# A change to a kernel

A Trainium2 kernel in Tile. Each change is traced through the code before it is run; then its result is given, and at the end why.

## The inputs

From the reference program:

~~~python
D_MODEL = 1024
BATCH = 1
SEQ = 512
DEPTH = 2
CHUNK = 64
N_META = 16
N_HEADS_A = 8
HEAD_DIM = 64
D_A = N_HEADS_A * HEAD_DIM
N_IDX_HEADS = 8
IDX_DIM = HEAD_DIM
TOPK_MAX = 256
POOL_WINDOWS = (2, 4, 8, 16)
N_POOL_GROUPS = len(POOL_WINDOWS)
D_B = D_MODEL // 2
POOL_GROUP_DIM = D_B // N_POOL_GROUPS
Q_BLOCK = 128
ROPE_THETA = 10000.0
EPS = 1e-6
NEG_INF = -1e30
IN_WIDTHS = (D_A, HEAD_DIM, HEAD_DIM, D_A, D_B, D_B, N_IDX_HEADS * IDX_DIM, IDX_DIM, N_IDX_HEADS, 2 * D_MODEL)
D_IN = sum(IN_WIDTHS)
kernel_name = 'hybrid_dsa_pool_gated_block'
_drawn_inputs = setup_inputs
def setup_inputs(seed: int = 0) -> dict:
    key = jax.random.key(seed)
    ks = jax.random.split(key, 12)
    def nrm(k, shape, scale):
        return scale * jax.random.normal(k, shape, jnp.float32)
    return {
        'x': nrm(ks[0], (BATCH, SEQ, D_MODEL), 1.0),
        'meta_tokens': nrm(ks[1], (N_META, D_MODEL), 1.0),
        'norm_gain': 1.0 + nrm(ks[2], (DEPTH, D_MODEL), 0.05),
        'w_in': nrm(ks[3], (DEPTH, D_MODEL, D_IN), D_MODEL ** -0.5),
        'q_norm_gain': 1.0 + nrm(ks[4], (DEPTH, HEAD_DIM), 0.05),
        'k_norm_gain': 1.0 + nrm(ks[5], (DEPTH, HEAD_DIM), 0.05),
        'pool_w': nrm(ks[6], (DEPTH, N_POOL_GROUPS, POOL_GROUP_DIM, POOL_GROUP_DIM), POOL_GROUP_DIM ** -0.5),
        'pool_b': nrm(ks[7], (DEPTH, D_B), 0.02),
        'pool_scale': 1.0 + nrm(ks[8], (DEPTH, D_B), 0.1),
        'w_branch_a': nrm(ks[9], (DEPTH, D_A, D_MODEL), D_A ** -0.5),
        'w_branch_b': nrm(ks[10], (DEPTH, D_B, D_MODEL), D_B ** -0.5),
        'w_out': nrm(ks[11], (DEPTH, D_MODEL, D_MODEL), D_MODEL ** -0.5),
    }
def setup_inputs(seed=0):
    import zlib
    import numpy as np
    out = dict(_drawn_inputs(seed))
    spreads = {}
    factors = {'q_norm_gain': 8.0, 'k_norm_gain': 8.0, 'pool_b': 6.016}
    for name, (base, spread) in spreads.items():
        noise = np.random.default_rng([zlib.crc32(name.encode()), seed]).standard_normal(out[name].shape)
        drawn = base * np.exp(spread * noise) if base else spread * noise
        out[name] = jnp.asarray(drawn.astype(out[name].dtype))
    for name, factor in factors.items():
        out[name] = (out[name] * factor).astype(out[name].dtype)
    return out
~~~

## The kernel

This version passes the check below. Parts that the changes do not touch are left out, as marked.

~~~python
from collections import deque
from contextlib import ExitStack, nullcontext
import concourse.bass as bass
import concourse.tile as tile
from concourse import mybir
from concourse._compat import with_exitstack
F32 = mybir.dt.float32
F32R = mybir.dt.float32r
AF = mybir.ActivationFunctionType
OP = mybir.AluOpType
AX = mybir.AxisListType
D = 1024
KT = D // 128
T = 528
# ... lines 15 to 22 left out
HB = 272
NCOL = 968
LB = 6
R_ATT = (1.4, 1.1)
FULL = 0.88
CAP = 1.5
W0 = 3
LAG0 = 2
LAG1 = 2
LAG2 = 3
# ... lines 33 to 42 stand in the diff
class Metered:
    def __init__(self, engine, cost):
        self.engine, self.cost, self.us = engine, cost, 0.0
    def __getattr__(self, name):
        fn = getattr(self.engine, name)
        def call(*a, **k):
            self.us += self.cost(name, *a)
            return fn(*a, **k)
        return call
def cols(ap):
# ... lines 53 to 56 left out
def pe_cost(name, out, a, b):
    if name == "transpose":
        return 0.056 if a.dtype == F32R else 0.107
    n = cols(b)
# ... lines 61 to 63 left out
def dve_cost(name, out, a=None, *rest):
    if name == "memset":
        return 0.1
    n = max(cols(out), cols(a))
    return 0.1 + n * (0.00052 if name in ("tensor_copy", "tensor_scalar") else 0.00104)
@with_exitstack
def tile_block(ctx: ExitStack, tc: tile.TileContext, x, meta, w_in, pool_w, w_a, w_b, w_out, rows, hgain, c_tab, out):
    nc = tc.nc
    act, gp = nc.scalar, nc.gpsimd
    pe, dve = Metered(nc.tensor, pe_cost), Metered(nc.vector, dve_cost)
    one = ctx.enter_context(tc.tile_pool(name="one", bufs=1))
    wpool = ctx.enter_context(tc.tile_pool(name="wpool", bufs=2))
    tmp = ctx.enter_context(tc.tile_pool(name="tmp", bufs=2))
    psum = ctx.enter_context(tc.tile_pool(name="psum", bufs=4, space=bass.MemoryType.PSUM))
    ctx.enter_context(tc.manual_schedule(engines={mybir.EngineType.PE, mybir.EngineType.DVE}))
    def f(ap):
        return ap.bitcast(F32)
    BANKS = {"d": 3, "a": 4, "v": 1}
    def bank(tag, dt=F32):
        return psum.tile([128, 512], dt, tag=tag, name=tag, bufs=BANKS[tag])
# ... lines 84 to 97 stand in the diff
    raws, ready = {}, {}
    def w_load():
        c = W["load"]
        if c >= len(chunks):
            return
        W["load"] += 1
        kt = chunks[c][0][0].shape[1]
        cols = 2048 // kt
        raws[c] = []
        for s in range(2):
            r = wpool.tile([128, kt // 2, cols], F32, tag="raw", name="raw", bufs=3)
            for src, o in chunks[c]:
# ... lines 110 to 115 stand in the diff
            return
# ... lines 117 to 131 stand in the diff
        def second():
# ... lines 133 to 141 stand in the diff
        W["use"] += 1
        if ahead:
            w_prep_enqueue()
        return ready.pop(c)
    pend = deque()
    fill = deque()
    count = [0]
    rate = [1]
    def later(fn, n=2):
        pend.append((count[0] + n, fn))
    def pump(n=1):
        for _ in range(n):
            while fill:
# ... lines 155 to 157 left out
                except StopIteration:
                    fill.popleft()
    credit = [0.0]
    sel = deque()
    spare, seen = [0.0], [0.0, 0.0]
    def half_done():
        credit[0] += rate[0] / 2
        n = int(credit[0])
        credit[0] -= n
        pump(n)
    def group_done():
        count[0] += 1
        due = [p for p in pend if p[0] <= count[0]]
        for p in due:
# ... lines 172 to 179 stand in the diff
        seen[0], seen[1] = pe.us, dve.us
        while spare[0] > 0 and sel:
            before = dve.us
            try:
                next(sel[0])
            except StopIteration:
                sel.popleft()
            spare[0] -= dve.us - before
        seen[1] = dve.us
    def flush():
        while pend:
            pend.popleft()[1]()
    def drain():
        while fill:
            pump()
    warm = one.tile([128, 1], F32, name="warm")
    ones = one.tile([128, 1], F32, name="ones")
    dve.memset(ones, 1.0)
    act.activation(warm, ones, AF.Exp)
    idle = tmp.tile([128, 544], F32R, tag="L", name="idle", bufs=LB)
    gp.memset(f(idle), 0.0)
    gp.tensor_copy(idle[:, :512], f(idle[:, :512]))
    def spin(n):
        ps = bank("d")
        for _ in range(n):
            pe.matmul(ps[:, :512], idle[:, :128], idle[:, :512], start=True, stop=True)
    spin(W0)
    consts = one.tile([128, NCOL], F32, name="consts")
    par = one.tile([32, 128], F32, name="par")
    gains = one.tile([128, 2, 2, 64], F32, name="gains")
    xt = one.tile([128, 4, D], F32, tag="C", name="xt")
    mt = one.tile([16, D], F32, tag="Alo", name="mt")
    dma = nc.sync.dma_start
    dma(consts[:, :128], c_tab[:, :128])
    dma(mt, meta)
    dma(par, rows)
    dma(xt[:, 0, :], x[0, 0:128, :])
    dma(xt[:, 1, :], x[0, 128:256, :])
    w_load()
    for t in range(2, 4):
        dma(xt[:, t, :], x[0, t * 128:(t + 1) * 128, :])
    dma(consts[:, 128:], c_tab[:, 128:])
    dma(gains, bass.AP(tensor=hgain.tensor, offset=hgain.offset, ap=[[0, 128], [128, 2], [64, 2], [1, 64]]))
    w_load()
    ident = consts[:, 0:128]
    rect = consts[:, 128:192].rearrange("p (g c) -> p g c", g=4)
    repl = consts[:16, 192:320]
    hmask = consts[:, 320:328]
    ctab = consts[:, 328:648].rearrange("p (t d) -> p t d", t=5)
    stab = consts[:, 648:968].rearrange("p (t d) -> p t d", t=5)
    identr = one.tile([128, 128], F32R, name="identr")
    act.copy(identr, ident)
    mhalf = one.tile([128, 1], F32, name="mhalf")
# ... lines 233 to 239 stand in the diff
    VM = one.tile([16, 64], F32, name="VM")
    wab = one.tile([128, 4, NH], F32, name="wab")
    wsg = one.tile([128, 4, NH], F32, name="wsg")
    Cq = one.tile([128, 5, 64], F32, name="Cq")
    Sq = one.tile([128, 5, 64], F32, name="Sq")
    Ck = one.tile([128, 5, 64], F32, name="Ck")
    Sk = one.tile([128, 5, 64], F32, name="Sk")
    BV = one.tile([128, 4, 2, 64], F32, name="BV")
    def small(n, name):
        return tmp.tile([128, n], F32, tag=f"sm{n}", name=name, bufs=6)
    def sheet(n, name):
        if n > HB:
            return tmp.tile([128, 544], F32, tag="L", name=name, bufs=LB)
        return tmp.tile([128, HB], F32, tag="tt", name=name, bufs=6)
    def tables(l):
        gk = tmp.tile([128, 64], F32, tag="gk", name="gk", bufs=1)
        gp.tensor_scalar(gk, gains[:, 1, l], -0.125, None, op0=OP.mult)
# ... lines 257 to 261 left out
        s4 = stab.rearrange("p t (a d) -> p t a d", a=2)
        for tab, g, w in ((Ck, gk, Sk), (Cq, gq, Sq)):
            gp.tensor_tensor(tab, ctab, bc(g), op=OP.mult)
            gp.tensor_tensor(w.rearrange("p t (a d) -> p t a d", a=2), s4, sw(g), op=OP.mult)
    def inv_rms(o, i):
        if i is not None:
            gp.tensor_scalar(o, i, EPS, None, op0=OP.add)
        gp.tensor_tensor(o, o, mhalf[:o.shape[0], :1].to_broadcast(list(o.shape)), op=OP.pow)
    hhi = one.tile([128, KT, T], F32R, name="hhi")
    hlo = one.tile([128, KT, T], F32R, name="hlo")
    H = hhi, hlo
    def norm_half(l, hf, rstd, lag=1, pool=(1, 3, 5, 7)):
        a, n = (0, HB) if hf == 0 else (HB, T - HB)
        rb = bank("a")
        for t in ((0, 1, 2) if hf == 0 else (3, 4)):
            s, m = TOK[t]
            pe.transpose(rb[:, s - a:s - a + m], rstd[:m, t:t + 1].to_broadcast([m, 128]), ident[:m, :m])
        ts_ = {}
# ... lines 280 to 286 stand in the diff
                j = k - lag
                t = ts_.pop(j)
                (gp if j in pool else dve).tensor_sub(hlo[:, j, a:a + n], t[:, :n], f(hhi[:, j, a:a + n]))
        return end.ins
    def tok_group(t, w, e=256):
        s, m = TOK[t]
# ... lines 293 to 303 stand in the diff
        pss = [bank("v"), bank("d"), bank("d")]
        first, last_ = range(KT // 2), range(KT // 2, KT)
        for a, b, ks in ((hi, w[0], first), (lo, w[0], first), (hi, w[0], last_), (lo, w[0], last_),
                         (hi, w[1], range(KT))):
            if a is hi and ks is last_:
                mid()
# ... lines 310 to 316 stand in the diff
        ps = bank("d")
        c = slice(mt_ * 128, (mt_ + 1) * 128)
        steps = [(w[0], r, k) for k in range(kt) for r in rhs] + [(w[1], rhs[0], k) for k in range(kt)]
        if late:
# ... lines 321 to 327 stand in the diff
    def swapped(ap, h):
        return ap.rearrange("p (h a d) -> p h a d", h=h, a=2)[:, :, ::-1, :]
    def kv_post(l, t, ps):
        s, m = TOK[t]
        p2 = ps[:m, :256].rearrange("p (g c) -> p g c", g=2)[:, :, 0:64]
        sq = tmp.tile([128, 64], F32, tag="tt", name="sq", bufs=6)
        ss = small(1, "ss")
        act.activation(sq[:m], ps[:m, 0:64], AF.Square, scale=HD ** -0.5, accum_out=ss[:m])
        rk = small(1, "rk")
        inv_rms(rk[:m], ss[:m])
        t1 = tmp.tile([128, HB], F32, tag="tt", name="t1", bufs=6)
        t2 = tmp.tile([128, HB], F32, tag="tt", name="t2", bufs=6)
        v1 = t1[:m, :128].rearrange("p (g d) -> p g d", g=2)
        for g, (C, S) in enumerate(((Ck, Sk), (ctab, stab))):
            dve.tensor_tensor(v1[:, g], p2[:, g], C[:m, t], op=OP.mult)
            dve.tensor_tensor(t2[:m, 64 * g:64 * g + 64].rearrange("p (a d) -> p a d", a=2),
                              p2[:, g].rearrange("p (a d) -> p a d", a=2)[:, ::-1, :],
                              S[:m, t].rearrange("p (a d) -> p a d", a=2), op=OP.mult)
        if t:
            act.activation(V[:, t - 1, :], ps[:, 64:128], AF.Copy, scale=0.5)
            act.activation(wab[:, t - 1], ps[:, 192:200], AF.Abs, scale=IDX_SCALE)
            act.activation(wsg[:, t - 1], ps[:, 192:200], AF.Sign, scale=-1.0 if t == 1 else 1.0)
        else:
            act.activation(VM, ps[:m, 64:128], AF.Copy, scale=0.5)
            def meta_values():
                rp = bank("a")
                pe.matmul(rp[:, :64], repl, VM, start=True, stop=True)
                for h in range(NH):
                    dve.tensor_scalar(BV[:, h // 2, h % 2, :], rp[:, :64], hmask[:, h:h + 1], None, op0=OP.mult)
            later(meta_values, 3)
        gp.tensor_tensor(t1[:m, :128], t1[:m, :128], t2[:m, :128], op=OP.add)
        ks = tmp.tile([128, 4, 128], F32R, tag="P", name="ks", bufs=3)
        k4 = ks[:m].rearrange("p (g a) (b d) -> p g a b d", g=2, b=2)
        b1 = v1[:, :, None, :].to_broadcast([m, 2, 2, 64])
        def second():
            dve.tensor_scalar(t1[:m, :64], t1[:m, :64], rk[:m], None, op0=OP.mult)
            act.copy(k4[:, :, 0], b1)
        def third():
            dve.tensor_sub(k4[:, :, 1], b1, f(k4[:, :, 0]))
        def trans():
            tp = bank("a", F32R)
            for j in range(4):
                pe.transpose(tp[:, j * 128:j * 128 + m], ks[:m, j, :], identr[:m, :m])
            t4 = f(tp).rearrange("p (g j c) -> p g j c", g=2, j=2)
            act.copy(KK[:, :, s:s + m], t4[:, 0, :, :m])
            act.copy(KI[0][:, :, s:s + m], t4[:, 1, :, :m])
# ... lines 374 to 376 left out
    def q_post(t, ps, normed, dst):
        s, m = TOK[t]
        p3 = ps[:m, :256].rearrange("p (h d) -> p h d", h=4)
        t1 = tmp.tile([128, HB], F32, tag="tt", name="t1", bufs=6)
        t2 = tmp.tile([128, HB], F32, tag="tt", name="t2", bufs=6)
        v1 = t1[:m, :256].rearrange("p (h d) -> p h d", h=4)
        C, S = (Cq[:m, t], Sq[:m, t]) if normed else (ctab[:m, t], stab[:m, t])
# ... lines 384 to 395 left out
            qs = tmp.tile([128, 544], F32R, tag="L", name="qs", bufs=LB)[:, :512].rearrange("p (h c) -> p h c", h=4)
# ... lines 397 to 404 left out
        def trans():
            tp = bank("a", F32R)
# ... lines 407 to 413 left out
    def index_steps(i, g, qS):
        n = NK[i]
        for hh in range(4):
            h = 4 * g + hh
            r = tmp.tile([128, 544], F32, tag="L", name="r", bufs=LB)
            for o, w in KPARTS[i]:
# ... lines 420 to 423 left out
                act.activation(r[:, n - 1::-1] if i == 0 else r[:, o:o + e], ps[:, :e], AF.Relu,
                               scale=wab[:, i, h:h + 1])
# ... lines 426 to 457 left out
    QS = {}
    SIL = {}
    split_q = []
    def attention(ensure):
# ... lines 462 to 476 left out
        def soft(u):
# ... lines 478 to 480 left out
            L = {}
            for hh, pi, o, w, ps in st[u]:
                if pi == 0:
                    L[hh] = tmp.tile([128, 544], F32, tag="L", name="lt", bufs=LB)
# ... lines 485 to 492 left out
        def scale(u):
            i, j = divmod(u, 4)
            n = NK[i]
            L, sm = st[u]
# ... lines 497 to 502 left out
        def turn(u):
            i = u // 4
            L = st[u]
            pts = []
            for b0 in range(1, i + 2, 2):
                bs = [b for b in (b0, b0 + 1) if b <= i + 1]
                tp = bank("a")
# ... lines 510 to 526 left out
        def meta_turn(i):
            tp = bank("a")
# ... lines 529 to 536 left out
        def gated(i):
            s = TOK[i + 1][0]
            dst = SIL["a"][:, :, s:s + 128]
            dve.tensor_tensor(dst, pvs[i].rearrange("p (a c) -> p a c", a=4), dst, op=OP.mult)
            split_q.append((s, 128))
        for u in range(-1, 17):
            if u + 1 < 16:
                logits(u + 1)
            if 0 <= u < 16:
                scale(u)
# ... lines 547 to 560 left out
    def meta_attn(qm):
        ps = bank("a")
# ... lines 563 to 567 left out
        lt = tmp.tile([128, 544], F32, tag="L", name="lt", bufs=LB)
        dve.tensor_reduce(mn, ps[:, :16], axis=AX.X, op=OP.min)
        act.activation(lt[:, :16], ps[:, :16], AF.Exp, scale=-1.0, bias=mn, accum_out=sm)
# ... lines 571 to 573 left out
        dve.tensor_scalar(lt[:, :16], lt[:, :16], rs, None, op0=OP.mult)
        yield
        tp = bank("a")
        pe.transpose(tp[:16, :128], lt[:, :16], ident)
        pt = tmp.tile([128, 4, 2, 16], F32, tag="P", name="pt", bufs=3)
        act.copy(pt[:16], tp[:16, :128].rearrange("p (a b c) -> p a b c", a=4, b=2))
        yield
        pv = bank("v")
        for p in range(2):
            pe.matmul(pv[64 * p:64 * p + 64, :64], VM, pt[:16, :, p, :], start=True, stop=True)
        yield
        dst = SIL["a"][:, :, 0:16]
# ... lines 586 to 591 stand in the diff
    junk = one.tile([128, D], F32, tag="Ahi", name="junk")
    def x_half(hf, after=None):
        a, n = (0, HB) if hf == 0 else (HB, T - HB)
        ts_ = (0, 1, 2) if hf == 0 else (3, 4)
        for t in ts_:
            s, m = TOK[t]
            src = mt if t == 0 else xt[:, t - 1, :]
            with tc.issue_after(after) if after else nullcontext():
                act.activation(junk[:m], src, AF.Square, scale=D ** -0.5, accum_out=ss0[:m, t:t + 1])
        for c in (slice(0, 2), slice(2, 3)) if hf == 0 else (slice(3, 5),):
            inv_rms(rstd[:, c], ss0[:, c])
        for t in ts_:
            s, m = TOK[t]
            src = mt if t == 0 else xt[:, t - 1, :]
            kk = KT if t == 0 else 4
            for k0 in range(0, KT, kk):
                tp = bank("v" if t == 0 else "a")
                for k in range(kk):
# ... lines 610 to 616 stand in the diff
    dve.tensor_scalar(psc, parT[:, 24:32], 0.5, None, op0=OP.mult)
    x_half(0)
    w_prep_enqueue(gp)
    flush_prep()
    halved = norm_half(0, 0, rstd, LAG0, ())
    def second_x():
        x_half(1, halved)
        tables(0)
    hooks = {0: second_x, 1: lambda: norm_half(0, 1, rstd, LAG1)}
    for l in range(2):
        full = [(0, 0, HB, 0), (1, HB, T - HB, 0)]
        halves = full if l == 0 else [(1, 16, T - 16, 0)]
        wk = chunk()
        KI[0] = one.tile([128, 2, T], F32R, tag="C", name="KI")
        rate[0] = R_IDX
        def index_queries(t, g, w):
            qi = tmp.tile([128, 4, 128], F32R, tag="B", name="qi", bufs=9)
            ps = tok_group(t, w)
            later(lambda: q_post(t, ps, False, qi), 1)
            later(lambda: fill.append(index_steps(t - 1, g, qi)), FI)
        pss = tok_trio(wk, hooks[0])
        flush_prep()
        w = chunk(ahead=False)
        for t in range(3):
            later(lambda t=t, ps=pss[t]: kv_post(l, t, ps), 1)
        group_done()
        hooks[1]()
        for what, t in (("q", 1), ("q", 2), ("k", 3), ("k", 4), ("q", 3), ("q", 4)):
            if what == "k":
                ps = tok_group(t, wk, KV)
                later(lambda t=t, ps=ps: kv_post(l, t, ps), 1)
            else:
                index_queries(t, 0, w)
            group_done()
            if (what, t) == ("k", 4):
                w_prep_enqueue()
        w = chunk()
        for t in range(1, 5):
            index_queries(t, 1, w)
            group_done()
        if l == 0:
            qm = one.tile([128, NH, 16], F32R, name="qm")
        def queries(g):
            w = chunk()
            for t in range(0 if l == 0 else 1, 5):
                if t == 0:
                    dst = qm[:, 4 * g:4 * g + 4, :]
                else:
                    dst = QS[t - 1, g] = tmp.tile([128, 4, 128], F32R, tag="B", name="qq", bufs=9)
# ... lines 666 to 671 stand in the diff
            for mi in range(2):
                j = 2 * c + mi
                for hf, a, n, o in halves:
                    ps = dense(w, mi, a, n)
                    th = sheet(n, "th")
                    act.activation(th[:, :n], ps[:, :n], AF.Tanh, scale=0.5)
                    later(lambda th=th, ps=ps, j=j, a=a, n=n: dve.scalar_tensor_tensor(
                        sb[:, j, a:a + n], th[:, :n], 1.0, ps[:, :n], op0=OP.add, op1=OP.mult), 1)
                    group_done()
        pw = one.tile([128, 4, 128], F32, tag="pw", name="pw")
        nc.sync.dma_start(pw, pool_w[l].rearrange("g c d -> c g d"))
        mhi = one.tile([128, 4, T], F32R, tag="Ahi", name="mhi")
        mlo = one.tile([128, 4, T], F32R, tag="Alo", name="mlo")
        def finish(j, u, cur):
            dve.scalar_tensor_tensor(cur[:, 16:544], cur[:, 16:544], 1.0 / (2 << j), u[:, 16:544], op0=OP.mult,
                                     op1=OP.subtract)
        def mix(j, u, pj, l=l, pw=pw, sb=sb, mhi=mhi, mlo=mlo, halves=halves):
            b = parT[:, 16 + 4 * l + j:17 + 4 * l + j]
            s = psc[:, 4 * l + j:4 * l + j + 1]
            pss = []
            for hf, a, n, o in halves:
                ps = bank("a")
                pe.matmul(ps[:, :n], pw[:, j, :], pj[:, 16 + a:16 + a + n], start=True, stop=True)
                pss.append(ps)
            def second():
                for (hf, a, n, o), ps in zip(halves, pss):
                    d = sb[:, j, a:a + n]
                    dve.scalar_tensor_tensor(d, ps[:, :n], b, d, op0=OP.add, op1=OP.mult)
                    act.activation(mhi[:, j, a:a + n], d, AF.Copy, scale=s)
            def third():
                for hf, a, n, o in halves:
                    dve.scalar_tensor_tensor(mlo[:, j, a:a + n], sb[:, j, a:a + n], s, f(mhi[:, j, a:a + n]),
                                             op0=OP.mult, op1=OP.subtract)
            later(second, 1)
            later(third, 2)
        drain()
        for c in (1, 0):
            w = chunk()
            for mi in (1, 0):
                j = 2 * c + mi
                u = tmp.tile([128, 544], F32, tag="L", name="u", bufs=LB)
                gp.memset(u[:, 0:16], 0.0)
                for hf, a, n, o in full:
                    ps = dense(w, mi, a, n)
                    act.copy(u[:, 16 + a:16 + a + n], ps[:, :n])
                    group_done()
                cur, other = u, None
                for e in range(j + 1):
                    d = 1 << e
                    lo_ = 2 * d - 1
                    nxt = other if other is not None else tmp.tile([128, 544], F32, tag="L", name="us", bufs=LB)
                    gp.tensor_tensor(nxt[:, lo_:544], cur[:, lo_:544], cur[:, lo_ - d:544 - d], op=OP.add)
                    other = cur if cur is not u else None
                    cur = nxt
                gp.tensor_tensor(cur[:, 16:32], cur[:, 16:32], rect[:, j, :], op=OP.mult)
                later(lambda j=j, u=u, cur=cur: finish(j, u, cur), UF + j // 2)
# ... lines 728 to 745 stand in the diff
        for c in range(2):
            w = chunk()
            for mi in range(2):
                j = 2 * c + mi
                for hf, a, n, o in halves:
                    ps = dense(w, mi, a, n)
                    th = sheet(n, "th")
                    act.activation(th[:, :n], ps[:, :n], AF.Tanh, scale=0.5)
                    later(lambda th=th, ps=ps, j=j, a=a, n=n: dve.scalar_tensor_tensor(
# ... lines 755 to 761 stand in the diff
                    try:
                        next(sel[0])
                    except StopIteration:
                        sel.popleft()
            yield from attention(ensure)
            if l == 0:
# ... lines 768 to 799 stand in the diff
            for mi in range(4):
                j = 4 * c + mi
                for hf, a, n, o in (halves if l == 0 else [(0, 16, HB - 16, 0), (1, HB, T - HB, 0)]):
                    ps = dense(w, mi, a, n, (ahi, alo), 4, True)
                    d = ta[j][:, a:a + n]
                    dve.scalar_tensor_tensor(d, d, 1.0, ps[:, :n], op0=OP.add, op1=OP.mult)
                    dve.tensor_add(d, d, zb[:, j, a:a + n])
                    act.copy(hhi[:, j, a:a + n], d)
# ... lines 808 to 813 stand in the diff
            dve.memset(mm, 1.0)
# ... lines 815 to 821 stand in the diff
                    elif j < KT - 1:
                        t = tmp.tile([128, HB], F32, tag="tt", name="tq", bufs=6)
                        act.activation(t[:, :n], d, AF.Square, scale=D ** -0.5)
                        gp.tensor_tensor(sq[:, a:a + n], sq[:, a:a + n], t[:, :n], op=OP.add)
                    else:
                        t = last[hf] = tmp.tile([128, HB], F32, tag="tt", name="tl", bufs=6)
                        act.activation(t[:, :n], d, AF.Square, scale=D ** -0.5)
                    group_done()
            last = {}
            def stats(hf):
                sp = bank("a")
                for t in ((0, 1, 2) if hf == 0 else (3, 4)):
                    s, m = TOK[t]
                    o = s - hf * HB
                    pe.matmul(sp[:m, t:t + 1], sq[:, s:s + m], ones, start=True, stop=False)
                    pe.matmul(sp[:m, t:t + 1], last[hf][:, o:o + m], ones, start=False, stop=True)
                c = slice(0, 3) if hf == 0 else slice(3, 5)
                for m, cc in ((16, slice(0, 1)), (128, slice(1, 3))) if hf == 0 else ((128, c),):
                    dve.tensor_scalar(mm[:m, cc], sp[:m, cc], EPS, None, op0=OP.add)
                inv_rms(mm[:, c], None)
            for c in range(2):
                w = chunk()
                for mi in range(2):
                    out_group(w, mi, 2 * c + mi, halves)
            w2 = chunk()
            flush_prep()
            w3 = chunk(ahead=False)
            for hs in (halves[:1], halves[1:]):
                for c, w in ((2, w2), (3, w3)):
                    for mi in range(2):
                        out_group(w, mi, 2 * c + mi, hs)
                    if c == 2 and hs[0][0] == 1:
                        w_prep_enqueue()
                if hs[0][0] == 0:
                    later(lambda: stats(0), 1)
                    later(lambda: norm_half(1, 0, mm, LAG2), 2)
            hooks = {0: lambda: stats(1), 1: lambda: norm_half(1, 1, mm, LAG3)}
        else:
            for c in range(4):
                w = chunk()
                for t in range(1, 5):
                    s, m = TOK[t]
                    hf = 0 if t <= 2 else 1
# ... lines 865 to 877 stand in the diff
                    nc.sync.dma_start(out[0, s - 16:s + 112, c * 256:(c + 1) * 256], ot[:, :256])
                    group_done()
_INS = ['x', 'meta_tokens', 'w_in', 'pool_w', 'w_branch_a', 'w_branch_b', 'w_out']
_OUT = (1, 512, 1024)
_INV_FREQ = [
    0x3f800000, 0x3f3ff911, 0x3f0ff59a, 0x3ed7e89b, 0x3ea1e89b, 0x3e72d423, 0x3e361887, 0x3e088d77,
    0x3dcccccd, 0x3d99940d, 0x3d6655c2, 0x3d2cba15, 0x3d0186e3, 0x3cc2434f, 0x3c91ad39, 0x3c5a7bf2,
    0x3c23d70a, 0x3bf5b9b0, 0x3bb8449c, 0x3b8a2e77, 0x3b4f3e38, 0x3b1b690d, 0x3ae91528, 0x3aaec98e,
    0x3a83126f, 0x3a44948c, 0x3a136a16, 0x39dd1725, 0x39a5cb60, 0x3978a815, 0x393a7753, 0x390bd472]
def _tables():
    import numpy as np
    inv = np.array(_INV_FREQ, np.uint32).view(np.float32)
    ang = (np.arange(T, dtype=np.float32)[:, None] * inv[None, :]).astype(np.float64)
# ... lines 891 to 900 left out
    for t, (a, n) in enumerate(TOK):
# ... lines 902 to 904 left out
def kernel(**inputs):
# ... lines 906 to 914 left out
    for name, a in given:
        arrays[f"in_{name}_dram"] = a
        args.append(nc.dram_tensor(f"in_{name}_dram", a.shape, mybir.dt.from_np(a.dtype), kind="ExternalInput").ap())
    args.append(nc.dram_tensor("out_0_dram", _OUT, F32, kind="ExternalOutput").ap())
# ... lines 919 to 922 left out
~~~

## The check

Each version is built for the chip and then run in the instruction-level simulator with its race detector on. The run must end, and the outputs must be finite and agree with the reference within bounds. A version can fail by a data race, a semaphore race, a deadlock, NaN or inf, wrong values, a read of memory that it has not written, or a refusal by the build. The simulator fills memory that was never written with NaN and refuses most reads of bytes that still belong to an earlier tile. Tile gives a tile its slot at its first write; tiles of one tag take their slots in the order in which the code first writes them, while other ready work may be reordered; a deadlock over slots is found when the kernel is built. The race detector takes semaphore waits and drains, with what follows from them, as order. Queue order serves between TensorE's matmuls and transposes, except in the row-tile case below; on another engine it does not order a compute instruction's write after an earlier compute instruction's read, whatever the distance. It also counts as data races, when nothing orders them, two engines on one PSUM bank and 32-partition quadrant, reads included; two matmuls from different row tiles of one tiling mode into one bank and quadrant; and two Pool instructions in which different Q7 cores both read or both write the same 16 partitions, the cores being counted from each operand's start partition. A wait on an engine's compute instruction covers its earlier compute instructions. Most reads of SBUF or PSUM bytes last written under another tensor's name are refused, padding included.

## Change 1, to the kernel above

~~~diff
--- before.py
+++ after.py
@@ -33,10 +33,10 @@
 LAG3 = 3
 FI = 6
 QN = 2
-MB = 1
 R_IDX = 3
 UF = 2
 QI = 3
+LEAD = 5
 NK = [144, 272, 400, 528]
 KPARTS = [[(0, 144)], [(0, 272)], [(0, 400)], [(0, 272), (272, 256)]]
 KV = 200
@@ -84,14 +84,16 @@
     def w_rows(w, c0, cols):
         return w.rearrange("(k p) e -> p k e", p=128)[:, :, c0:c0 + cols]
     chunks = []
+    mixed = set()
     for l in range(2):
         wi = w_rows(w_in[l], 0, w_in.shape[2])
         chunks.append([(wi[:, :, 512:640], 0), (wi[:, :, 2688:2816], 128)])
         mb = [3784, 4040, 4296, 4552]
-        order = [2176, 2432, 1664, 1920, 1408, 1152, *mb[:MB], 0, 640, 896, 256, *mb[MB:]]
+        order = [2176, 2432, 1664, 1920, 1408, 1152, 0, 640, 896, 256]
         chunks += [[(wi[:, :, c:c + 256], 0)] for c in order]
         chunks += [[(w_rows(w_b[l], c, 512), 0)] for c in (0, 512)]
-        chunks += [[(wi[:, :, c:c + 256], 0)] for c in (2760, 3016, 3272, 3528)]
+        mixed |= set(range(len(chunks), len(chunks) + 8))
+        chunks += [[(wi[:, :, c:c + 256], 0)] for c in (*mb, 2760, 3016, 3272, 3528)]
         chunks += [[(w_rows(w_a[l], c, 512), 0)] for c in (0, 512)]
         chunks += [[(w_rows(w_out[l], c, 256), 0)] for c in (0, 256, 512, 768)]
     W = {"load": 0, "prep": 0, "use": 0}
@@ -110,6 +112,14 @@
                 nc.sync.dma_start(r[:, :, o:o + src.shape[2]], src[:, s * kt // 2:(s + 1) * kt // 2, :])
             raws[c].append(r)
     prep_q = deque()
+    hold = [10 ** 6]
+    popped = [0]
+    progress = {}
+    def prep_one():
+        popped[0] += 1
+        prep_q.popleft()()
+    def w_tile():
+        return wpool.tile([128, 1024], F32R, tag="w", name="w", bufs=8)
     def w_prep_enqueue(eng=dve):
         c = W["prep"]
         if c >= len(chunks):
@@ -117,15 +127,21 @@
         W["prep"] += 1
         kt = chunks[c][0][0].shape[1]
         cols = 2048 // kt
-        hi = wpool.tile([128, kt, cols], F32R, tag="whi", name="whi")
-        lo = wpool.tile([128, kt, cols], F32R, tag="wlo", name="wlo")
-        ready[c] = (hi, lo)
+        ready[c] = {}
+        if c in mixed:
+            prep_q.extend(mixed_prep(c))
+            return
+        parts = ready[c] = ([], [])
+        def split(which):
+            t = w_tile().rearrange("p (k e) -> p k e", e=cols)
+            parts[which].extend(t[:, k] for k in range(kt // 2))
+            return t
+        his = {}
         def high(s):
-            a, b = s * kt // 2, (s + 1) * kt // 2
-            act.copy(hi[:, a:b], raws[c][s])
+            his[s] = split(0)
+            act.copy(his[s], raws[c][s])
         def low(s):
-            a, b = s * kt // 2, (s + 1) * kt // 2
-            eng.tensor_sub(lo[:, a:b], raws[c][s], f(hi[:, a:b]))
+            eng.tensor_sub(split(1), raws[c][s], f(his[s]))
             if s == 1:
                 del raws[c]
                 w_load()
@@ -133,9 +149,58 @@
             low(0)
             high(1)
         prep_q.extend((lambda: high(0), second, lambda: low(1)))
+    def mixed_prep(c):
+        r0, r1 = raws[c]
+        blk = {"a11": r0[:, :, 0:128], "a21": r0[:, :, 128:256], "a12": r1[:, :, 0:128], "a22": r1[:, :, 128:256]}
+        src = {"a11": "a11", "a12": "a12", "a22": "a22", "s3": "a11", "s2": "a11", "s1": "a21", "s4": "a12"}
+        ops = ready[c]
+        def hi(n):
+            t = w_tile().rearrange("p (s k e) -> p s k e", s=2, k=4)
+            ops[n] = t
+            act.copy(t[:, 0], blk[src[n]])
+        def lo(n):
+            dve.tensor_sub(ops[n][:, 1], blk[src[n]], f(ops[n][:, 0]))
+        def mix(eng, n, x, y, op):
+            eng.tensor_tensor(blk[src[n]], blk[src[x]], blk[src[y]], op=op)
+        def i0():
+            hi("a11")
+        def i1():
+            lo("a11")
+            mix(gp, "s3", "a11", "a21b", OP.subtract)
+        def i2():
+            hi("s3")
+            hi("a12")
+            mix(gp, "s1", "a21b", "a22", OP.add)
+        def i3():
+            lo("s3")
+            lo("a12")
+            mix(dve, "s2", "a22", "s3", OP.subtract)
+            hi("s1")
+        def i4():
+            lo("s1")
+            hi("s2")
+        def i5():
+            lo("s2")
+            mix(dve, "s4", "a12", "s2", OP.subtract)
+            hi("a22")
+        def i6():
+            lo("a22")
+            hi("s4")
+        def i7():
+            lo("s4")
+            del raws[c]
+            w_load()
+        def counted(fn):
+            def item():
+                fn()
+                progress[c] += 1
+            return item
+        src["a21b"] = "a21"
+        progress[c] = 0
+        return [counted(fn) for fn in (i0, i1, i2, i3, i4, i5, i6, i7)]
     def flush_prep():
         while prep_q:
-            prep_q.popleft()()
+            prep_one()
     def chunk(ahead=True):
         flush_prep()
         c = W["use"]
@@ -172,8 +237,9 @@
             pend.remove(p)
         for p in due:
             p[1]()
-        if prep_q:
-            prep_q.popleft()()
+        if prep_q and hold[0]:
+            hold[0] -= 1
+            prep_one()
         half_done()
         spare[0] += FULL * (pe.us - seen[0]) - (dve.us - seen[1])
         spare[0] = min(spare[0], CAP)
@@ -233,7 +299,8 @@
     dve.memset(mhalf, -0.5)
     parT = one.tile([128, 32], F32, name="parT")
     psc = one.tile([128, 8], F32, name="psc")
-    res = one.tile([128, KT, T], F32, name="res")
+    RES = [one.tile([128, KT, T], F32, tag="R", name="res")]
+    dram = ctx.enter_context(tc.tile_pool(name="dram", bufs=1, space=bass.MemoryType.DRAM))
     KK = one.tile([128, 2, T], F32R, name="KK")
     KI = {}
     V = one.tile([128, 4, 64], F32, name="V")
@@ -280,7 +347,7 @@
         for k in range(KT + lag):
             if k < KT:
                 t = ts_[k] = tmp.tile([128, 544], F32, tag="L", name="t", bufs=LB)
-                dve.scalar_tensor_tensor(t[:, :n], res[:, k, a:a + n], parT[:, l * 8 + k:l * 8 + k + 1], rb[:, :n],
+                dve.scalar_tensor_tensor(t[:, :n], RES[0][:, k, a:a + n], parT[:, l * 8 + k:l * 8 + k + 1], rb[:, :n],
                                          op0=OP.mult, op1=OP.mult)
                 end = act.copy(hhi[:, k, a:a + n], t[:, :n])
             if k >= lag:
@@ -293,11 +360,11 @@
         ps = bank("d")
         for h in H:
             for k in range(KT):
-                pe.matmul(ps[:m, :e], h[:, k, s:s + m], w[0][:, k, :e], start=k == 0 and h is hhi, stop=False)
+                pe.matmul(ps[:m, :e], h[:, k, s:s + m], w[0][k][:, :e], start=k == 0 and h is hhi, stop=False)
                 if h is hlo and k == 3:
                     half_done()
         for k in range(KT):
-            pe.matmul(ps[:m, :e], hhi[:, k, s:s + m], w[1][:, k, :e], start=False, stop=k == KT - 1)
+            pe.matmul(ps[:m, :e], hhi[:, k, s:s + m], w[1][k][:, :e], start=False, stop=k == KT - 1)
         return ps
     def tok_trio(w, mid):
         hi, lo = H
@@ -310,7 +377,7 @@
             for k in ks:
                 for t in range(3):
                     s, m = TOK[t]
-                    pe.matmul(pss[t][:m, :KV], a[:, k, s:s + m], b[:, k, :KV], start=a is hi and b is w[0] and k == 0,
+                    pe.matmul(pss[t][:m, :KV], a[:, k, s:s + m], b[k][:, :KV], start=a is hi and b is w[0] and k == 0,
                               stop=b is w[1] and k == KT - 1)
         return pss
     def dense(w, mt_, a, n, rhs=H, kt=KT, late=False):
@@ -321,7 +388,7 @@
             steps.sort(key=lambda e: e[1] is rhs[1])
         parts = max(n * kt // 1024, 1)
         for e, (ww, r, k) in enumerate(steps):
-            pe.matmul(ps[:, :n], ww[:, k, c], r[:, k, a:a + n], start=e == 0, stop=e == len(steps) - 1)
+            pe.matmul(ps[:, :n], ww[k][:, c], r[:, k, a:a + n], start=e == 0, stop=e == len(steps) - 1)
             if (e + 1) % (len(steps) // parts) == 0 and e + 1 < len(steps):
                 (group_done if (e + 1) * 4 // len(steps) == 2 and parts == 4 else half_done)()
         return ps
@@ -586,6 +653,128 @@
         dve.tensor_tensor(dst, pv[:, :64].rearrange("p (a c) -> p a c", a=4), dst, op=OP.mult)
         split_q.append((0, 16))
         yield
+    def sums_of_h(s0, n2):
+        ts_ = one.tile([128, 2, 2, 4, T // 2], F32R, tag="R", name="hsum")
+        t1_ = one.tile([128, 2, 4, T // 2], F32R, tag="Alo", name="hsum1")
+        x1 = [tmp.tile([128, 2, n2], F32, tag="B", name="x1", bufs=9) for _ in range(2)]
+        full = slice(s0, s0 + 2 * n2)
+        c0, c1 = slice(s0, s0 + n2), slice(s0 + n2, s0 + 2 * n2)
+        ab, xs = {}, {}
+        def whole(i):
+            for k in (i, i + 4):
+                t = ab[k] = tmp.tile([128, 544], F32, tag="L", name="hsheet", bufs=LB)
+                gp.tensor_tensor(t[:, :2 * n2], f(hhi[:, k, full]), f(hlo[:, k, full]), op=OP.add)
+        def dest(n, i, s):
+            if n == 4:
+                return H[s][:, i, c1]
+            return ts_[:, n - 2, s, i, :n2]
+        def sums(i):
+            a, b = ab.pop(i), ab.pop(i + 4)
+            a0, a1, b0, b1 = a[:, :n2], a[:, n2:2 * n2], b[:, :n2], b[:, n2:2 * n2]
+            t1 = x1[i // 2][:, i % 2]
+            t = {n: sheet(n2, f"x{n}")[:, :n2] for n in (3, 2, 4)}
+            dve.tensor_tensor(t1, a1, a0, op=OP.subtract)
+            dve.tensor_tensor(t[3], b1, a1, op=OP.subtract)
+            dve.tensor_tensor(t[2], b1, t1, op=OP.subtract)
+            dve.tensor_tensor(t[4], b0, t[2], op=OP.subtract)
+            for n in (3, 2, 4):
+                act.copy(dest(n, i, 0), t[n])
+            xs[i] = t
+        def lows(i):
+            for n, t in xs.pop(i).items():
+                dve.tensor_sub(dest(n, i, 1), t, f(dest(n, i, 0)))
+        def last_sum():
+            for g in range(2):
+                act.copy(t1_[:, 0, 2 * g:2 * g + 2, :n2], x1[g])
+            for g in range(2):
+                dve.tensor_sub(t1_[:, 1, 2 * g:2 * g + 2, :n2], x1[g], f(t1_[:, 0, 2 * g:2 * g + 2, :n2]))
+        todo = deque([lambda: whole(0)])
+        for i in range(4):
+            if i < 3:
+                todo.append(lambda i=i: whole(i + 1))
+            todo.append(lambda i=i: sums(i))
+            todo.append(lambda i=i: lows(i))
+        operands = {
+            "a11": lambda s, k: H[s][:, k, c0],
+            "a12": lambda s, k: H[s][:, 4 + k, c0],
+            "s4": lambda s, k: H[s][:, 4 + k, c1],
+            "s1": lambda s, k: t1_[:, s, k, :n2],
+            "s2": lambda s, k: ts_[:, 0, s, k, :n2],
+            "s3": lambda s, k: ts_[:, 1, s, k, :n2],
+            "a22": lambda s, k: H[s][:, k, c1],
+        }
+        return todo, last_sum, operands
+    ROLES = [(0, 1, 2), (2, 0, 1), (1, 2, 0)]
+    NEEDS = {"a11": 1, "a12": 3, "s2": 5, "s1": 4, "s3": 3, "s4": 7, "a22": 6}
+    def mix_gates(zb, ta, s0, n2, operands, splits, alos):
+        base = popped[0]
+        for q in range(8):
+            c = W["use"]
+            W["use"] += 1
+            ops = ready[c]
+            w_prep_enqueue()
+            bs = [bank("d") for _ in range(3)]
+            U, S, X = (bs[r] for r in ROLES[q % 3])
+            done = [0]
+            def product(ps, name, start):
+                while progress[c] <= NEEDS[name]:
+                    prep_one()
+                B, wt = operands[name], ops[name]
+                for k in range(4):
+                    for e, (x, y) in enumerate(((0, 0), (0, 1), (1, 0))):
+                        pe.matmul(ps[:, :n2], wt[:, x, k], B(y, k), start=start and k == e == 0,
+                                  stop=k == 3 and e == 2, skip_group_check=True)
+            def end():
+                done[0] += 1
+                group_done()
+                if popped[0] < base + 8 * q + done[0] + LEAD and prep_q:
+                    prep_one()
+            def gate(eh, t, src, in_sheet):
+                j = 2 * q + eh
+                cs = slice(s0 + t * n2, s0 + (t + 1) * n2)
+                if q < 4:
+                    th = src if in_sheet else sheet(n2, "th")[:, :n2]
+                    act.activation(th, src, AF.Tanh, scale=0.5)
+                    d = zb[:, j, cs]
+                    later(lambda: dve.scalar_tensor_tensor(d, th, 1.0, d, op0=OP.add, op1=OP.mult), 1)
+                else:
+                    act.activation(ta[j - KT][:, cs], src, AF.Tanh, scale=0.5)
+            def total(eh, t, ps, part):
+                o = sheet(n2, "c")[:, :n2]
+                dve.tensor_tensor(o, ps[:, :n2], part, op=OP.add)
+                gate(eh, t, o, True)
+            def out(ps, name):
+                o = sheet(n2, name)[:, :n2]
+                act.copy(o, ps[:, :n2])
+                return o
+            if q >= 4:
+                for j in (2 * q - KT, 2 * q + 1 - KT):
+                    ta[j] = tmp.tile([128, T], F32, tag="B", name="ta", bufs=9)
+            product(U, "a11", True)
+            p1 = out(U, "p1")
+            end()
+            product(X, "a12", True)
+            end()
+            product(U, "s2", False)
+            u = out(U, "u2")
+            total(0, 0, X, p1)
+            end()
+            product(S, "s1", True)
+            p5 = out(S, "p5")
+            end()
+            product(U, "s3", False)
+            total(1, 1, U, p5)
+            end()
+            product(S, "s4", False)
+            if q == 7:
+                alos()
+            end()
+            product(U, "a22", False)
+            total(0, 1, S, u)
+            gate(1, 0, U[:, :n2], False)
+            end()
+            splits()
+            ready.pop(c)
     ss0 = one.tile([128, 5], F32, name="ss0")
     rstd = one.tile([128, 5], F32, name="rstd0")
     dve.memset(ss0, 1.0)
@@ -610,7 +799,7 @@
                     c = (k0 + k) * 128
                     pe.transpose(tp[:, k * m:(k + 1) * m], src[:, c:c + 128], ident[:m, :m])
                 (act.copy if (t, k0) == (2, 0) else dve.tensor_copy)(
-                    res[:, k0:k0 + kk, s:s + m], tp[:, :kk * m].rearrange("p (k c) -> p k c", k=kk))
+                    RES[0][:, k0:k0 + kk, s:s + m], tp[:, :kk * m].rearrange("p (k c) -> p k c", k=kk))
     tp = bank("d")
     pe.transpose(tp[:, :32], par, ident[:32, :32])
     dve.tensor_copy(parT, tp[:, :32])
@@ -666,6 +855,9 @@
                 ps = tok_group(t, w)
                 later(lambda t=t, ps=ps, dst=dst: q_post(t, ps, True, dst), 1)
                 group_done()
+        kept = dram.tile([128, KT, T], F32, name=f"kept{l}")
+        for k in range(KT):
+            later(lambda k=k, kept=kept, r=RES[0]: dma(kept[:, k, :], r[:, k, :]), 1 + k)
         sb = one.tile([128, 4, T], F32, tag="D", name="silb")
         for c in range(2):
             w = chunk()
@@ -728,18 +920,6 @@
                 later(lambda j=j, u=u, cur=cur: mix(j, u, cur), UF + 1 + j // 2)
         zb = one.tile([128, KT, T], F32, tag="C", name="zb")
         ta = {}
-        def merge(w, j0, dst):
-            for mi in range(2):
-                j = j0 + mi
-                if dst is None:
-                    ta[j] = tmp.tile([128, T], F32, tag="B", name="ta", bufs=9)
-                for hf, a, n, o in halves:
-                    ps = dense(w, mi, a, n)
-                    act.activation(ta[j][:, a:a + n] if dst is None else dst[:, j, a:a + n], ps[:, :n], AF.Tanh,
-                                   scale=0.5)
-                    group_done()
-        for c in range(MB):
-            merge(chunk(), 2 * c, zb)
         queries(0)
         sa = one.tile([128, 4, T], F32, tag="D", name="sila")
         SIL["a"] = sa
@@ -755,7 +935,6 @@
                         sa[:, j, a:a + n], th[:, :n], 1.0, ps[:, :n], op0=OP.add, op1=OP.mult), 1)
                     group_done()
         queries(1)
-        merge(chunk(), 2 * MB, zb)
         def attend():
             def ensure(i):
                 while len(sel) > (1 if i < 2 else 0):
@@ -768,32 +947,43 @@
                 yield from meta_attn(qm)
         fill.append(attend())
         rate[0] = R_ATT[l]
-        for c in range(MB + 1, 4):
-            merge(chunk(), 2 * c, zb)
+        s0, n2 = (0, T // 2) if l == 0 else (16, (T - 16) // 2)
+        sums, last_sum, operands = sums_of_h(s0, n2)
         for c in range(2):
             w = chunk()
+            if c == 1:
+                hold[0] = 4
             for mi in range(4):
                 j = 4 * c + mi
                 for hf, a, n, o in halves:
                     ps = dense(w, mi, a, n, (mhi, mlo), 4)
-                    d = zb[:, j, a:a + n]
-                    later(lambda d=d, ps=ps, n=n: dve.scalar_tensor_tensor(d, d, 1.0, ps[:, :n], op0=OP.add,
-                                                                           op1=OP.mult), 1)
+                    act.copy(zb[:, j, a:a + n], ps[:, :n])
+                    for _ in range(1 if l == 0 else 2):
+                        if sums:
+                            sums.popleft()()
                     group_done() if hf else half_done()
+        hold[0] = 10 ** 6
+        while sums:
+            sums.popleft()()
+        last_sum()
         ahi = one.tile([128, 4, T], F32R, tag="Ahi", name="ahi")
         alo = one.tile([128, 4, T], F32R, tag="Alo", name="alo")
+        alo_q = []
         def splits():
             while split_q:
                 a, n = split_q.pop(0)
                 act.copy(ahi[:, :, a:a + n], sa[:, :, a:a + n])
-                later(lambda a=a, n=n: dve.tensor_sub(alo[:, :, a:a + n], sa[:, :, a:a + n], f(ahi[:, :, a:a + n])), 1)
+                alo_q.append((a, n))
+        def alos():
+            while alo_q:
+                a, n = alo_q.pop(0)
+                dve.tensor_sub(alo[:, :, a:a + n], sa[:, :, a:a + n], f(ahi[:, :, a:a + n]))
         if l == 0:
             tables(1)
-        for c in range(4):
-            merge(chunk(), 2 * c, None)
-            splits()
+        mix_gates(zb, ta, s0, n2, operands, splits, alos)
         drain()
         splits()
+        alos()
         flush()
         for c in range(2):
             w = chunk()
@@ -808,6 +998,11 @@
                     gp.tensor_sub(hlo[:, j, a:a + n], d, f(hhi[:, j, a:a + n]))
                     if hf:
                         group_done()
+                if c == 0:
+                    if mi == 0:
+                        RES[0] = one.tile([128, KT, T], F32, tag="R", name="res")
+                    for k in (2 * mi, 2 * mi + 1):
+                        dma(RES[0][:, k, :], kept[:, k, :])
         if l == 0:
             sq = tmp.tile([128, 544], F32, tag="L", name="sqs", bufs=LB)
             mm = one.tile([128, 5], F32, name="msq")
@@ -815,7 +1010,7 @@
             def out_group(w, mi, j, halves):
                 for hf, a, n, o in halves:
                     ps = dense(w, mi, a, n)
-                    d = res[:, j, a:a + n]
+                    d = RES[0][:, j, a:a + n]
                     dve.scalar_tensor_tensor(d, ps[:, :n], 0.5, d, op0=OP.mult, op1=OP.add)
                     if j == 0:
                         act.activation(sq[:, a:a + n], d, AF.Square, scale=D ** -0.5)
@@ -865,13 +1060,13 @@
                     o = s - hf * HB
                     tp = bank("a")
                     for b in range(2):
-                        pe.transpose(tp[:, b * 128:(b + 1) * 128], res[:, 2 * c + b, s:s + 128], ident)
+                        pe.transpose(tp[:, b * 128:(b + 1) * 128], RES[0][:, 2 * c + b, s:s + 128], ident)
                     rt = tmp.tile([128, HB], F32, tag="tt", name="rt", bufs=6)
                     act.copy(rt[:, :256], tp[:, :256])
                     ps = bank("d")
                     for k in range(KT):
                         for jj, (h, ww) in enumerate(((hhi, w[0]), (hhi, w[1]), (hlo, w[0]))):
-                            pe.matmul(ps[:, :256], h[:, k, s:s + m], ww[:, k, :], start=k == 0 and jj == 0,
+                            pe.matmul(ps[:, :256], h[:, k, s:s + m], ww[k], start=k == 0 and jj == 0,
                                       stop=k == KT - 1 and jj == 2)
                     ot = tmp.tile([128, HB], F32, tag="tt", name="ot", bufs=6)
                     dve.scalar_tensor_tensor(ot[:, :256], ps[:, :256], 0.5, rt[:, :256], op0=OP.mult, op1=OP.add)
~~~

### Trace

1. The hunks in order.
- Constants: `MB` goes, `LEAD = 5` comes. The chunk list puts the eight gate chunks after `w_b` and records them in `mixed`.
- Prep: `hold`, `popped`, `progress`, `prep_one`. One tag "w" (8 bufs, [128,1024] F32R) replaces "whi"/"wlo". `mixed_prep` forms weight sums inside the raw tiles.
- `res` becomes `RES[0]` under tag "R", and a DRAM pool is added. Weights become lists indexed `w[k]`.
- `sums_of_h` uses "R", "Alo", "B", "L" and "tt". `mix_gates` uses three "d" banks and 7 products per chunk.
- `kept` copies out, `zb` is evacuated by ACT, `alos` is added, and `RES` is reloaded.

2. Chunk order. The uses are wk, 2176, 2432, silb 1664/1920, pool 1408/1152, queries 0, sila 640/896, queries 256, w_b x2, eight mixed, w_a x2, w_out x4. The list gives the same order. `mb` comes first, so q<4 gates `zb` and q>=4 fills `ta[j - KT]`, as before.

3. Space. The old w tiles were 2 tags x 2 x 8192 B = 32768 B; now 8 x 4096 B = 32768 B. `hsum` is 16*264*4 = 16896 B, equal to `res`. `hsum1` is 8448 B, equal to `mlo`. `x1` is 2112 B, equal to `ta`. There is no growth.

4. Is the algebra right? In the weights, a11/a21 are the low k rows and a12/a22 the high ones.
- s3 = a11-a21, s1 = a21+a22, s2 = a22-s3, s4 = a12-s2.
- Activations: t1 = a1-a0, t3 = b1-a1, t2 = b1-t1, t4 = b0-t2, with the sign already turned.
- U = M1, then +s2·t2, +s3·t3, +a22·t4, which is the lower left.
- X + p1 is the upper left. S = s1·t1 + s4·b1, plus u, is the upper right. U before a22, plus p5, is the lower right.
All four Winograd outputs match.

5. In-place sums. `lo("a11")` precedes `mix(gp, "s3", ...)`; `lo("s3")` precedes s2, `lo("s1")` follows its `hi`, and `lo("a12")` precedes s4. `src["a21b"]` is set before any item runs. `NEEDS` against the items holding each `lo`: a11 1, a12 3, s3 3, s1 4, s2 5, a22 6, s4 7. All agree.

6. PSUM bits. `start=start and k == e == 0` clears a bank once at each of U, X and S. Later products lack it, so they add; the Trainium skill's PSUM page says `last_mm` has no effect and engine reads leave the bits alone. 264 fp32 fit one bank. Copies out of U are ordered against the next product by tracked dependencies.

7. H overwritten: `dest(4, i)` writes H[s][:, i, c1]. Only "a22" reads those columns later. `whole(i)` reads k=i before `sums(i)` writes it. For l=1, s0=16 and n2=256 stay inside the written columns, and columns 256..263 of `hsum` are never read.

8. "w" slots, q=0. w_b1 holds 4. `hold[0] = 4` admits i0..i3, which is 4 tiles (a11, s3, a12, s1), so 8. After a11, i4 and i5 run; after a12, i6 and i7; after s2, M1's i0 and i1 make 8 tiles, of which three are already read. The count stays at 8 or below to the end.
q=1 begins with 7 live. a11 ends (6), i0 makes 7, i1 none; a12 ends (6), i2 makes 8; then each product frees one and each of i3 to i6 takes one, i7 none. Middle trips repeat this.

9. Last trip, q=7: the next chunk is ordinary. After a11, 6 are live; high(0) makes 7, low(0) 8, and high(1) is the ninth, waiting for the a12 product. That product is next on PE and needs none of these. After a12, `low(1)` on DVE needs a slot that the s2 product frees. Can a PE instruction between them wait on DVE work behind `low(1)`? `half_done` pumps at most one step there (0.7 or 0.55 credit). The printed meta steps put PE ahead of the work that follows within a step. Beyond its weights and sums, prepared earlier, s2 itself waits only for ACT's copy of U. The bodies of `turn` and `logits` are partly left out, so no cycle can be shown.

10. "B" slots: eight QS tiles plus two x1 make 10 against 9. x1[1] is first written in `sums(2)`. If logits(1) is not yet issued, DVE waits for it. What PE needs first is the w_b dense work, whose banks ACT now evacuates, and weights flushed by `chunk()`. logits(1) precedes the first turn on PE, so the wait appears able to end. For the `ta` tiles, pump calls before the last pair number 49 now against 40 formerly, apart from w_b, so the pressure is no greater.

11. "L" slots: two `whole` pairs take 4 of 6 for the interval between `whole(i + 1)` and `sums(i)`, with at most one attention step between in layer 0. A new lt may wait there. A lock would need a DVE instruction of that step reading lt before `sums(i)`; lines 485 to 492 are left out. This remains a possible fault.

12. "tt" in `mix_gates`: first writes are p1, u2, c, p5, c, c, th. p1 ends at the first total and the first c at the next `end()`, so six slots turn over.

13. "R" and "Alo". The eight `kept` DMAs fall due within eight groups, well before `hsum` is written. The reload covers k 0..7 during the first w_a chunk, after every product and before `out_group` or the last transposes. `hsum1` is written after all w_b matmuls have read `mlo`. `alo` is first written at q=7 after s4, so the s1 product, last reader of `hsum1`, precedes it. The DRAM tile is a tracked tile.

14. `mixed_prep` reads `raws[c]` at enqueue. Chunk c+1 was loaded when prep of c-1 ended, so the key exists. DVE and Pool operands are SBUF F32/F32R on 128 partitions, and Pool touches no PSUM.

15. Weighing: no certain fault was found in values, reads or space. The riskiest new access is `low(1)` at q=7, taking a "w" slot that `product(U, "s2", False)` frees; that product depends on nothing behind it on DVE. The remaining danger is a slot deadlock through the unprinted attention lines. The forecast is a pass, with deadlock as the alternative.

Verdict before the run: it passes the check (chance of passing: 69 in 100).

### Result

The version deadlocked.

~~~text
DeadlockException: Deadlock detected!
Tile raw_7441 (needed by I-7442, InstDMACopy from kernel.py::112) is waiting for a slot of tag 'raw' (without tag= or offset=, a tile's tag is its name) of pool 'wpool' (bufs=3); all of that tag's slots are held by raw_7282, raw_7284, raw_7439.
Tile lt_7552 (needed by I-7553, InstCustomDveAnt from kernel.py::50) is waiting for a slot of tag 'L' of pool 'tmp' (bufs=6); all of that tag's slots are held by hsheet_7509, hsheet_7511, hsheet_7513, hsheet_7515, lt_7550, qs_7490.
If the tiles on a line above must be live at the same time, raise bufs= for their tag or give some of them another tag.
  line 1114, in kernel: with tile.TileContext(nc) as tc:
~~~

## Trying a fix

Step 11 left this fault open. `hsheet_7509` to `hsheet_7515` are `whole(0)` and `whole(1)`, popped together by layer 1's `range(1 if l == 0 else 2)`. With `qs_7490` and `lt_7550` they fill `L`'s six slots. `lt_7552` blocks DVE before `sums(0)`. No sheet may outlive its item.

~~~diff
--- before.py
+++ after.py
@@ -658,11 +658,5 @@
         t1_ = one.tile([128, 2, 4, T // 2], F32R, tag="Alo", name="hsum1")
         x1 = [tmp.tile([128, 2, n2], F32, tag="B", name="x1", bufs=9) for _ in range(2)]
-        full = slice(s0, s0 + 2 * n2)
         c0, c1 = slice(s0, s0 + n2), slice(s0 + n2, s0 + 2 * n2)
-        ab, xs = {}, {}
-        def whole(i):
-            for k in (i, i + 4):
-                t = ab[k] = tmp.tile([128, 544], F32, tag="L", name="hsheet", bufs=LB)
-                gp.tensor_tensor(t[:, :2 * n2], f(hhi[:, k, full]), f(hlo[:, k, full]), op=OP.add)
         def dest(n, i, s):
             if n == 4:
@@ -670,18 +664,16 @@
             return ts_[:, n - 2, s, i, :n2]
         def sums(i):
-            a, b = ab.pop(i), ab.pop(i + 4)
-            a0, a1, b0, b1 = a[:, :n2], a[:, n2:2 * n2], b[:, :n2], b[:, n2:2 * n2]
             t1 = x1[i // 2][:, i % 2]
             t = {n: sheet(n2, f"x{n}")[:, :n2] for n in (3, 2, 4)}
-            dve.tensor_tensor(t1, a1, a0, op=OP.subtract)
-            dve.tensor_tensor(t[3], b1, a1, op=OP.subtract)
-            dve.tensor_tensor(t[2], b1, t1, op=OP.subtract)
-            dve.tensor_tensor(t[4], b0, t[2], op=OP.subtract)
+            for o, k, cs in ((t1, i, c0), (t[3], i, c1), (t[2], i + 4, c1), (t[4], i + 4, c0)):
+                gp.tensor_tensor(o, f(hhi[:, k, cs]), f(hlo[:, k, cs]), op=OP.add)
+            dve.tensor_tensor(t1, t[3], t1, op=OP.subtract)
+            dve.tensor_tensor(t[3], t[2], t[3], op=OP.subtract)
+            dve.tensor_tensor(t[2], t[2], t1, op=OP.subtract)
+            dve.tensor_tensor(t[4], t[4], t[2], op=OP.subtract)
             for n in (3, 2, 4):
                 act.copy(dest(n, i, 0), t[n])
-            xs[i] = t
-        def lows(i):
-            for n, t in xs.pop(i).items():
-                dve.tensor_sub(dest(n, i, 1), t, f(dest(n, i, 0)))
+            for n in (3, 2, 4):
+                dve.tensor_sub(dest(n, i, 1), t[n], f(dest(n, i, 0)))
         def last_sum():
             for g in range(2):
@@ -689,10 +681,5 @@
             for g in range(2):
                 dve.tensor_sub(t1_[:, 1, 2 * g:2 * g + 2, :n2], x1[g], f(t1_[:, 0, 2 * g:2 * g + 2, :n2]))
-        todo = deque([lambda: whole(0)])
-        for i in range(4):
-            if i < 3:
-                todo.append(lambda i=i: whole(i + 1))
-            todo.append(lambda i=i: sums(i))
-            todo.append(lambda i=i: lows(i))
+        todo = deque([lambda i=i: sums(i) for i in range(4)])
         operands = {
             "a11": lambda s, k: H[s][:, k, c0],
@@ -959,7 +946,6 @@
                     ps = dense(w, mi, a, n, (mhi, mlo), 4)
                     act.copy(zb[:, j, a:a + n], ps[:, :n])
-                    for _ in range(1 if l == 0 else 2):
-                        if sums:
-                            sums.popleft()()
+                    if c and sums:
+                        sums.popleft()()
                     group_done() if hf else half_done()
         hold[0] = 10 ** 6
~~~

The sums no longer take `L` slots. Pool writes the four quarters straight into `x1` and three `tt` sheets, and DVE turns them in place, so no sheet outlives its item. No space is added. Waiting for the second `w_b` chunk likely lets `q_post` release its `tt` tiles. Remaining risks are `tt` sheets in left-out attention lines, the tenth `B` tile, and `low(1)` at q=7, which waits for the `s2` product. Chance of passing: 66 in 100.

The patched version passed the check.

The pass confirms that the `L` deadlock is gone; the patched version was not run on a chip. The patch cures the fault but gives up the early `whole(i + 1)` and all sums in the first `w_b` chunk. The delay `if c and sums`, which rests partly on left-out `q_post` lines, was not tested alone. "No sheet may outlive its item" is too strict: at the stop that the message shows, two sheets, one `qs` and two `lt` would make five. Issuing `sums(i)` before `whole(i + 1)` is another place to mend. How many `lt` tiles are live later rests on left-out attention lines.

## Why change 1 failed

The rule comes from the message and the order of issue: under `manual_schedule`, DVE waits at a tile's first write, so the DVE instructions that release the needed slot have to be issued before it. The `hsheet` tiles were released only by the subtractions of `sums`, behind both first writes of `lt`. Before the change this loop put no sheets under "L", so `qs` and the `lt` tiles had the six slots without them.

On a chip. The build stops while the instructions are being ordered, so no program exists and nothing reaches a chip.

The trace in hindsight. Step 11 found the right tag and then left it open: "two `whole` pairs take 4 of 6 ... with at most one attention step between in layer 0." It never ran layer 1, where `for _ in range(1 if l == 0 else 2)` pops both `whole` calls at once. It also counted no `qs`, although `qs` is printed with `tag="L"` and `queries(1)` comes before this loop.

Step 11 asked for a DVE instruction reading `lt` before `sums(i)`. A first write to `lt` on DVE is enough. Step 15 then named the "w" slot at q=7 as the riskiest access, although the unfinished count was that of "L". The patched version keeps the "w" code of step 9 and passes. It also keeps the "B" tiles of step 10, but issues `sums(2)` later, so its pass does not settle that count at the old timing.

To carry over. When new temporaries join a tag shared with interleaved generator work, count every live holder of that tag at each point where the generator may run, for each layer's issue rate, and check that a releasing instruction on a manually ordered engine precedes the first write on that engine that needs the slot.
